# A change to a kernel

A Trainium2 kernel in Tile. Each change is traced through the code before it is run; then its result is given, and at the end why.

## The reference

~~~python
import jax, jax.numpy as jnp
from jax import lax
import numpy as np
D_MODEL = 2048
BATCH = 1
SEQ = 256
DEPTH = 2
CTX_LEN = 256
GRID_W = 64
D_MIX = D_MODEL
HEAD_DIM = 128
ATTN_W = D_MIX // 2
N_HEADS = ATTN_W // HEAD_DIM
N_KV_HEADS = 2
GQA_GROUP = N_HEADS // N_KV_HEADS
KV_W = N_KV_HEADS * HEAD_DIM
POOL_W = D_MIX // 4
POOL_WINDOWS = (2, 4, 8, 16)
POOL_GROUPS = len(POOL_WINDOWS)
POOL_GC = POOL_W // POOL_GROUPS
FOURIER_W = D_MIX - ATTN_W - POOL_W
FOURIER_GROUPS = 4
FOURIER_GC = FOURIER_W // FOURIER_GROUPS
OFF_Q = 0
OFF_K = OFF_Q + ATTN_W
OFF_V = OFF_K + KV_W
OFF_POOL = OFF_V + KV_W
OFF_FOURIER = OFF_POOL + POOL_W
OFF_GATE = OFF_FOURIER + FOURIER_W
IN_W = OFF_GATE + D_MIX
Q_BLOCK = 128
ROPE_THETA = 10000.0
AXIS_ROT = HEAD_DIM // 2
EPS = 1e-6
kernel_name = "hybrid_gqa_pool_fourier_prefix_dit"
def rmsnorm(x, g):
    xf = x.astype(jnp.float32)
    y = xf * lax.rsqrt(jnp.mean(xf * xf, axis=-1, keepdims=True) + EPS)
    return (y * g.astype(jnp.float32)).astype(x.dtype)
def axial_rope_tables(n):
    rows_count = n // GRID_W
    row = jnp.broadcast_to(jnp.arange(rows_count, dtype=jnp.float32)[:, None], (rows_count, GRID_W)).reshape(-1)
    col = jnp.broadcast_to(jnp.arange(GRID_W, dtype=jnp.float32)[None, :], (rows_count, GRID_W)).reshape(-1)
    inv = ROPE_THETA ** (-jnp.arange(0, AXIS_ROT, 2, dtype=jnp.float32) / AXIS_ROT)
    ang = jnp.stack([row[:, None] * inv, col[:, None] * inv], axis=1)
    return jnp.cos(ang), jnp.sin(ang)
def apply_axial_rope(x, cos, sin):
    B, N, H, _ = x.shape
    xr = x.astype(jnp.float32).reshape(B, N, H, 2, 2, AXIS_ROT // 2)
    x1, x2 = xr[..., 0, :], xr[..., 1, :]
    c = cos[None, :, None]
    s = sin[None, :, None]
    out = jnp.stack([x1 * c - x2 * s, x2 * c + x1 * s], axis=-2)
    return out.reshape(B, N, H, HEAD_DIM).astype(x.dtype)
def attend(qg, keys, vals):
    s = jnp.einsum('bqkgd,bskd->bkgqs', qg, keys, preferred_element_type=jnp.float32) * (HEAD_DIM ** -0.5)
    p = jax.nn.softmax(s, axis=-1).astype(vals.dtype)
    return jnp.einsum('bkgqs,bskd->bqkgd', p, vals)
def latent_attention(q, k, v, kc, vc):
    B, N = q.shape[:2]
    keys = jnp.concatenate([kc, k], axis=1)
    vals = jnp.concatenate([vc, v], axis=1)
    nb = N // Q_BLOCK
    qb = q.reshape(B, nb, Q_BLOCK, N_KV_HEADS, GQA_GROUP, HEAD_DIM).transpose(1, 0, 2, 3, 4, 5)
    o = lax.map(lambda qi: attend(qi, keys, vals), qb)
    return o.transpose(1, 0, 2, 3, 4, 5).reshape(B, N, ATTN_W)
def context_attention(qc, kc, vc):
    B, C = qc.shape[:2]
    qg = qc.reshape(B, C, N_KV_HEADS, GQA_GROUP, HEAD_DIM)
    return attend(qg, kc, vc).reshape(B, C, ATTN_W)
def multiscale_pool(u, pool_w, pool_scale):
    B, N, _ = u.shape
    uf = u.astype(jnp.float32).reshape(B, N, POOL_GROUPS, POOL_GC)
    cs = jnp.concatenate([jnp.zeros((B, 1, POOL_GROUPS, POOL_GC), jnp.float32), jnp.cumsum(uf, axis=1)], axis=1)
    t = jnp.arange(N, dtype=jnp.int32)
    outs = []
    for gi, win in enumerate(POOL_WINDOWS):
        lo = jnp.clip(t - win // 2, 0, N - 1)
        hi = jnp.clip(t + (win - win // 2) - 1, 0, N - 1)
        cnt = (hi - lo + 1).astype(jnp.float32)
        csg = cs[:, :, gi]
        win_sum = jnp.take(csg, hi + 1, axis=1) - jnp.take(csg, lo, axis=1)
        outs.append(win_sum / cnt[None, :, None] - uf[:, :, gi])
    pooled = jnp.stack(outs, axis=2).astype(u.dtype)
    y = jnp.einsum('bngc,gcd->bngd', pooled, pool_w).reshape(B, N, POOL_W)
    return y * pool_scale
def fourier_mix(u, fourier_w):
    B, N, _ = u.shape
    uf = u.astype(jnp.float32).reshape(B, N, FOURIER_GROUPS, FOURIER_GC)
    f = jnp.fft.fft2(uf, axes=(1, 3), norm='ortho').real.astype(u.dtype)
    return jnp.einsum('bngc,gcd->bngd', f, fourier_w).reshape(B, N, FOURIER_W)
def split_proj(p):
    return (p[..., OFF_Q:OFF_K], p[..., OFF_K:OFF_V], p[..., OFF_V:OFF_POOL],
            p[..., OFF_POOL:OFF_FOURIER], p[..., OFF_FOURIER:OFF_GATE], p[..., OFF_GATE:])
def merge_branches(att, u_pool, u_four, g, pool_w, pool_scale, fourier_w, w_out):
    mixed = jnp.concatenate([att, multiscale_pool(u_pool, pool_w, pool_scale), fourier_mix(u_four, fourier_w)], axis=-1)
    return (mixed * jax.nn.silu(g)) @ w_out
def setup_inputs(seed: int = 0) -> dict:
    key = jax.random.key(seed)
    ks = jax.random.split(key, 20)
    f32 = jnp.float32
    nrm = lambda k, shape: jax.random.normal(k, shape, f32)
    return {
        "x": nrm(ks[0], (BATCH, SEQ, D_MODEL)),
        "c": nrm(ks[1], (BATCH, D_MODEL)),
        "ctx": nrm(ks[2], (BATCH, CTX_LEN, D_MODEL)),
        "c_ctx": nrm(ks[3], (D_MODEL,)),
        "ada_w": nrm(ks[4], (DEPTH, D_MODEL, 3 * D_MODEL)) * (0.5 * D_MODEL ** -0.5),
        "ada_b": nrm(ks[5], (DEPTH, 3 * D_MODEL)) * 0.01,
        "norm_g": 1.0 + 0.02 * nrm(ks[6], (DEPTH, D_MODEL)),
        "w_in": nrm(ks[7], (DEPTH, D_MODEL, IN_W)) * (D_MODEL ** -0.5),
        "q_norm_g": 1.0 + 0.02 * nrm(ks[8], (DEPTH, HEAD_DIM)),
        "k_norm_g": 1.0 + 0.02 * nrm(ks[9], (DEPTH, HEAD_DIM)),
        "pool_w": nrm(ks[10], (DEPTH, POOL_GROUPS, POOL_GC, POOL_GC)) * (POOL_GC ** -0.5),
        "pool_scale": 1.0 + 0.02 * nrm(ks[11], (DEPTH, POOL_W)),
        "fourier_w": nrm(ks[12], (DEPTH, FOURIER_GROUPS, FOURIER_GC, FOURIER_GC)) * (FOURIER_GC ** -0.5),
        "w_out": nrm(ks[13], (DEPTH, D_MIX, D_MODEL)) * (D_MIX ** -0.5),
        "final_norm_g": 1.0 + 0.02 * nrm(ks[14], (D_MODEL,)),
    }
def reference(x, c, ctx, c_ctx, ada_w, ada_b, norm_g, w_in, q_norm_g, k_norm_g,
              pool_w, pool_scale, fourier_w, w_out, final_norm_g):
    B, N, _ = x.shape
    C = ctx.shape[1]
    cos, sin = axial_rope_tables(N)
    xc = ctx
    for l in range(DEPTH):
        last = l == DEPTH - 1
        shift, scale, gate = jnp.split(jax.nn.silu(c) @ ada_w[l] + ada_b[l], 3, axis=-1)
        shift_c, scale_c, gate_c = jnp.split(jax.nn.silu(c_ctx) @ ada_w[l] + ada_b[l], 3, axis=-1)
        h = rmsnorm(x, norm_g[l]) * (1.0 + scale[:, None]) + shift[:, None]
        hc = rmsnorm(xc, norm_g[l]) * (1.0 + scale_c) + shift_c
        if last:
            pkv = hc @ w_in[l][:, OFF_K:OFF_POOL]
            kc, vc = pkv[..., :KV_W], pkv[..., KV_W:]
        else:
            qc, kc, vc, upc, ufc, gc = split_proj(hc @ w_in[l])
        kc = rmsnorm(kc.reshape(B, C, N_KV_HEADS, HEAD_DIM), k_norm_g[l])
        vc = vc.reshape(B, C, N_KV_HEADS, HEAD_DIM)
        q, k, v, up, uf, g = split_proj(h @ w_in[l])
        q = apply_axial_rope(rmsnorm(q.reshape(B, N, N_HEADS, HEAD_DIM), q_norm_g[l]), cos, sin)
        k = apply_axial_rope(rmsnorm(k.reshape(B, N, N_KV_HEADS, HEAD_DIM), k_norm_g[l]), cos, sin)
        v = v.reshape(B, N, N_KV_HEADS, HEAD_DIM)
        att = latent_attention(q, k, v, kc, vc)
        out = merge_branches(att, up, uf, g, pool_w[l], pool_scale[l], fourier_w[l], w_out[l])
        x_new = x + gate[:, None] * out
        if not last:
            qc = rmsnorm(qc.reshape(B, C, N_HEADS, HEAD_DIM), q_norm_g[l])
            attc = context_attention(qc, kc, vc)
            outc = merge_branches(attc, upc, ufc, gc, pool_w[l], pool_scale[l], fourier_w[l], w_out[l])
            xc = xc + gate_c * outc
        x = x_new
    return rmsnorm(x, final_norm_g)
_drawn_inputs = setup_inputs
def setup_inputs(seed=0):
    import zlib
    import numpy as np
    out = dict(_drawn_inputs(seed))
    spreads = {}
    factors = {'ctx': 5.366,
     'ada_b': 8.0,
     'norm_g': 8.0,
     'q_norm_g': 8.0,
     'k_norm_g': 8.0,
     'pool_scale': 8.0,
     'final_norm_g': 2.787}
    for name, (base, spread) in spreads.items():
        noise = np.random.default_rng([zlib.crc32(name.encode()), seed]).standard_normal(out[name].shape)
        drawn = base * np.exp(spread * noise) if base else spread * noise
        out[name] = __import__('jax').numpy.asarray(drawn.astype(out[name].dtype))
    for name, factor in factors.items():
        out[name] = (out[name] * factor).astype(out[name].dtype)
    return out
~~~

## The kernel

This version passes the check below. Parts that the changes do not touch are left out, as marked.

~~~python
import math
from contextlib import ExitStack
import numpy as np
import concourse.bacc as bacc
import concourse.bass as bass
import concourse.tile as tile
from concourse import mybir
from concourse._compat import with_exitstack
from concourse.bass_utils import run_bass_kernel_spmd
F32 = mybir.dt.float32
F32R = mybir.dt.float32r
I32 = mybir.dt.int32
BF16 = mybir.dt.bfloat16
AF = mybir.ActivationFunctionType
ALU = mybir.AluOpType
AX = mybir.AxisListType
P = 128
D = 2048
KT = D // P
N = 256
C = 256
T = N + C
# ... lines 23 to 29 stand in the diff
    ctx: ExitStack,
    tc: tile.TileContext,
    xT: bass.AP,
    vec: bass.AP,
    cb: bass.AP,
    ada0: bass.AP,
    adar: bass.AP,
    wb: bass.AP,
    wg: bass.AP,
    wo: bass.AP,
    wgs: bass.AP,
    gqk: bass.AP,
    pw: bass.AP,
    fw: bass.AP,
    rope: bass.AP,
    band: bass.AP,
    icnt: bass.AP,
    dft: bass.AP,
    cc: bass.AP,
    sel: bass.AP,
    ident: bass.AP,
    out: bass.AP,
):
    nc = tc.nc
    V, S, G, PE = nc.vector, nc.scalar, nc.gpsimd, nc.tensor
    const = ctx.enter_context(tc.tile_pool(name="const", bufs=1))
    hp = ctx.enter_context(tc.tile_pool(name="hp", bufs=1))
    ap_ = ctx.enter_context(tc.tile_pool(name="ap", bufs=1))
    wp = ctx.enter_context(tc.tile_pool(name="wp", bufs=3))
    t2p = ctx.enter_context(tc.tile_pool(name="t2p", bufs=9))
    sp = ctx.enter_context(tc.tile_pool(name="sp", bufs=4))
    mm = ctx.enter_context(tc.tile_pool(name="mm", bufs=4, space=bass.MemoryType.PSUM))
    sm = ctx.enter_context(tc.tile_pool(name="sm", bufs=4, space=bass.MemoryType.PSUM))
    late = {}
    count = [0]
    def name(s):
        count[0] += 1
        return f"{s}_{count[0]}"
    def t2(s, shape=(P, 512), dt=F32):
        return t2p.tile(list(shape), dt, tag="t2", name=name(s))
    def mmt():
        return mm.tile([P, 512], F32, tag="mm", name=name("mm"))
    def smt():
        return sm.tile([P, 512], F32, tag="sm", name=name("sm"))
    vt = const.tile([P, VW], F32, name="vt")
    nc.sync.dma_start(vt, vec)
    xk = []
    for g in range(4):
        a = ap_.tile([P, 4, T], F32, tag=f"A{g}", name=f"x0_{g}")
        nc.sync.dma_start(a, xT[:, 4 * g : 4 * g + 4])
        xk.append(a)
    idt = const.tile([P, P], F32, name="idt")
    nc.sync.dma_start(idt, ident)
    selt = const.tile([P, 2], F32, name="selt")
    nc.sync.dma_start(selt, sel)
    ones = const.tile([P, P], F32, name="ones")
    V.memset(ones, 1.0)
    epst = const.tile([P, 1], F32, name="epst")
    V.memset(epst, EPS)
    acc = const.tile([P, 64, 2, 2], F32, name="acc")
    V.memset(acc, 0.0)
    ab = [const.tile([P, 2, KT, 2], F32, name=f"ab{l}") for l in range(2)]
    gate = [const.tile([P, KT, 2], F32, name=f"gate{l}") for l in range(2)]
    adab = vt[:, VB : VB + 96]
    ng = vt[:, VG : VG + 32]
    fg = vt[:, VF : VF + 16]
    psc = vt[:, VS : VS + 8]
    def silu(dst, src, tmp):
        S.activation(tmp, src, AF.Tanh, scale=0.5)
# ... lines 99 to 113 stand in the diff
        for v in range(2):
            for j in range(4):
                t = t2("cbtmp")
                silu(cbt[:, v, 512 * j : 512 * j + 512], cbt[:, v, 512 * j : 512 * j + 512], t)
    def ada_units():
# ... lines 119 to 127 stand in the diff
                            junk, raw, 1.0, cbt[:, v, 1024 * h : 1024 * h + 1024],
                            op0=ALU.mult, op1=ALU.mult, accum_out=acc[:, u, h, v : v + 1],
                        )
# ... lines 131 to 143 stand in the diff
        V.tensor_add(dst, dst, adab[:, b0 : b0 + n].unsqueeze(2).to_broadcast([P, n, 2]))
    def scale_cols(dst, l):
        V.tensor_scalar(dst, dst, 1.0, None, op0=ALU.add)
        V.tensor_mul(dst, dst, ng[:, l * KT : (l + 1) * KT].unsqueeze(2).to_broadcast([P, KT, 2]))
    def rstd_row(ss, r):
        S.activation(r, ss, AF.Sqrt, bias=epst, scale=1.0 / D)
        V.reciprocal(r, r)
        return r
    def rsqrt_small(ss, n, final):
        v = sp.tile([P, n], F32, tag="nv", name=name("nv"))
        V.tensor_scalar(v, ss, 1.0 / P, EPS, op0=ALU.mult, op1=ALU.add)
        y = sp.tile([P, n], F32, tag="ny", name=name("ny"))
        t = sp.tile([P, n], F32, tag="nt", name=name("nt"))
        yi, vi = y.bitcast(I32), v.bitcast(I32)
        V.tensor_scalar(yi, vi, 1, None, op0=ALU.logical_shift_right)
        V.tensor_scalar(yi, yi, -1, 0x5F3759DF, op0=ALU.mult, op1=ALU.add)
        for i in range(3):
            f = final if i == 2 else 1.0
            V.scalar_tensor_tensor(t, v, -0.5 * f, y, op0=ALU.mult, op1=ALU.mult)
            V.tensor_mul(t, t, y)
            V.scalar_tensor_tensor(y, t, 1.5 * f, y, op0=ALU.add, op1=ALU.mult)
        return y
    class H:
        def __init__(self, nt, tag):
            self.hi = [hp.tile([P, nt], F32R, tag=f"hh{k}", name=name(tag + "h")) for k in range(KT)]
            self.lo = [hp.tile([P, nt], F32R, tag=f"hl{k}", name=name(tag + "l")) for k in range(KT)]
    def make_h(h, k, x, rstd, l, vs=(0, 1)):
        xn = t2("xn", (P, T))
        al = slice(vs[0] * N, vs[-1] * N + N)
        V.tensor_mul(xn[:, al], x[:, al], rstd[:, al])
        for v in vs:
            c = slice(v * N, v * N + N)
            V.tensor_scalar(xn[:, c], xn[:, c], ab[l][:, 1, k, v : v + 1], ab[l][:, 0, k, v : v + 1], op0=ALU.mult, op1=ALU.add)
        split(xn[:, al], h.hi[k][:, al], h.lo[k][:, al])
    def b_piece(h, accs, kk, hi, lo):
        for tt, a in enumerate(accs):
            c = slice(tt * P, tt * P + P)
            for j in range(2):
                k = 2 * kk + j
                PE.matmul(a, h.hi[k][:, c], hi[:, j], start=(k == 0), stop=False)
                PE.matmul(a, h.hi[k][:, c], lo[:, j], start=False, stop=False)
                PE.matmul(a, h.lo[k][:, c], hi[:, j], start=False, stop=(k == KT - 1))
    def b_chunk(l, ch, h, ntt, nfill):
        accs = [mmt() for _ in range(ntt)]
        for kk in range(8):
            hi, lo = wpiece(wb[l, ch, kk], (P, 2, 512))
            b_piece(h, accs, kk, hi, lo)
            fill(nfill)
        return accs
    def a_tile(w, h, order, nt, nfill):
        a = mmt()
        for half in range(2):
            hi, lo = wpiece(w[half], (P, 8, P))
            for j in range(8):
                k = order[half * 8 + j]
                st, en = half == 0 and j == 0, half == 1 and j == 7
                PE.matmul(a[:, :nt], hi[:, j], h.hi[k][:, :nt], start=st, stop=False)
                PE.matmul(a[:, :nt], hi[:, j], h.lo[k][:, :nt], start=False, stop=False)
                PE.matmul(a[:, :nt], lo[:, j], h.hi[k][:, :nt], start=False, stop=en)
            fill(nfill)
        return a
    def evac_tok(accs, ntt, ncol=512):
        hi = late["q8"].tile([P, 4, 512], F32R, tag="q8", name=name("uh"))
        lo = late["q8"].tile([P, 4, 512], F32R, tag="q8", name=name("ul"))
        for tt in range(ntt):
            split(accs[tt], hi[:, tt], lo[:, tt])
        return hi, lo
    def mm3(o, ah, al, bh, bl, start=True, stop=True):
        PE.matmul(o, ah, bh, start=start, stop=False)
        PE.matmul(o, ah, bl, start=False, stop=False)
        PE.matmul(o, al, bh, start=False, stop=stop)
    def pool_branch(l, u, mixed, off, nst):
        nt = nst * N
        pwt = t2("pw", (P, 4, P))
        nc.sync.dma_start(pwt, pw[l])
        for g in range(4):
# ... lines 220 to 237 left out
            for s in range(nst):
                V.scalar_tensor_tensor(
                    mixed[2][:, g, off + s * N : off + s * N + N], y[:, s * N : s * N + N], psc[:, l * 4 + g : l * 4 + g + 1], it,
                    op0=ALU.mult, op1=ALU.mult,
                )
    def f4(s, shape):
        return late["f4"].tile(list(shape), F32R, tag="f4", name=name(s))
    def fourier_branch(l, u, mixed, off, nst):
        nt = nst * N
        fwt = t2("fw", (P, 512))
        nc.sync.dma_start(fwt, fw[l])
        cct = t2("cct", (P, 2, P))
        nc.sync.dma_start(cct, cc)
        dr = wp.tile([P, 2, 512], F32, tag="raw", name=name("dft"))
        nc.sync.dma_start(dr, dft)
        dh, dl = f4("dh", (P, 2, 512)), f4("dl", (P, 2, 512))
        split(dr, dh, dl)
        fh, fl = f4("fh", (P, 2, 512)), f4("fl", (P, 2, 512))
        for i in range(2):
            f = smt()
            PE.matmul(f, cct[:, i], fwt, start=True, stop=True)
            fs = 1.0 / math.sqrt(N * P)
            S.activation(fh[:, i], f, AF.Copy, scale=fs)
            V.scalar_tensor_tensor(fl[:, i], f, fs, fh[:, i].bitcast(F32), op0=ALU.mult, op1=ALU.subtract)
        for g in range(4):
            c = slice(g * P, g * P + P)
            y = smt()
            for s in range(nst):
                z = smt()
                for mt in range(2):
                    mm3(z, u[0][:, 2 * s + mt, c], u[1][:, 2 * s + mt, c], dh[:, mt], dl[:, mt], mt == 0, mt == 1)
                zh, zl = t2("zh", (P, 512), F32R), t2("zl", (P, 512), F32R)
                split(z, zh, zl)
                for i in range(2):
                    ci = slice(i * N, i * N + N)
                    mm3(y[:, s * N : s * N + N], fh[:, i, c], fl[:, i, c], zh[:, ci], zl[:, ci], i == 0, i == 1)
            S.copy(mixed[3][:, g, off : off + nt], y[:, :nt])
    def rope_tables(l):
        gt = t2("gqk", (P, 4, P))
        nc.sync.dma_start(gt, gqk[l])
        rt = t2("rope", (P, 2, 2, P))
        nc.sync.dma_start(rt, rope)
        gc = const.tile([P, 2, P], F32, tag="gc", name=name("gc"))
        V.tensor_copy(gc, gt[:, 0:4:2])
        tabs = []
        for w in range(2):
            tb = const.tile([P, 2, 2, P], F32, tag=f"tab{w}", name=name("tab"))
            for i in range(2):
# ... lines 286 to 320 stand in the diff
            r = t2("raw")
# ... lines 322 to 344 stand in the diff
                tp = smt()
                for h in range(4):
                    PE.transpose(tp[:, h * P : h * P + P], ps[h][:, i * P : i * P + P], idt)
                ph, pl = t2("pth", (P, 512), F32R), t2("ptl", (P, 512), F32R)
                split(tp, ph, pl)
# ... lines 350 to 355 stand in the diff
        if l == 0:
            mixed = [None] * 4
            for g in range(4):
                mixed[g] = ap_.tile([P, 4, T], F32, tag=f"A{g}", name=name("mix"))
        else:
            mixed = xs
# ... lines 362 to 367 stand in the diff
            mx = mixed[m // 4][:, m % 4, off : off + nt]
# ... lines 369 to 377 stand in the diff
        for tt, a in enumerate(accs):
            r = t2("kraw", (P, 256))
# ... lines 380 to 406 stand in the diff
        if l == 0:
            xs = [None] * 4
            for g in (2, 3, 0, 1):
                xs[g] = ap_.tile([P, 4, T], F32, tag=f"A{g}", name=name("x1"))
                nc.sync.dma_start(xs[g], xT[:, 4 * g : 4 * g + 4])
        fill_to(32 if l == 0 else 128)
# ... lines 413 to 418 stand in the diff
                x = xs[k // 4][:, k % 4, s * N : s * N + N]
                V.scalar_tensor_tensor(x, a[:, s * N - n0 : s * N - n0 + N], gate[l][:, k, s : s + 1], x, op0=ALU.mult, op1=ALU.add)
            x = xs[k // 4][:, k % 4, n0:n1]
            sq = t2("sq", (P, nt))[:, n0:n1]
            S.activation(sq, x, AF.Square)
            if k == 0:
                V.tensor_copy(accv[:, n0:n1], sq)
            elif k < KT - 1:
                V.tensor_add(accv[:, n0:n1], accv[:, n0:n1], sq)
            else:
                ss = smt()[:, : n1 - n0]
                PE.matmul(ss, ones, accv[:, n0:n1], start=True, stop=False)
                PE.matmul(ss, ones, sq, start=False, stop=True)
                rstd_row(ss, rstd[:, n0:n1])
# ... lines 433 to 439 stand in the diff
            for s in range(2):
                a = mmt()
                c = slice(s * N, s * N + N)
                for half, (hi, lo) in enumerate(ws):
                    for j in range(8):
                        kk = korder[half * 8 + j]
                        mm3(a[:, :N], hi[:, j], lo[:, j], m.hi[kk][:, c], m.lo[kk][:, c], half + j == 0, half * 8 + j == 15)
                finish(k, a, (s,))
        return xs, rstd
    def gate_evac(a, nt):
        th = t2("th", (P, nt))
        S.activation(th, a[:, :nt], AF.Tanh, scale=0.5)
        V.scalar_tensor_tensor(th, th, 1.0, a[:, :nt], op0=ALU.add, op1=ALU.mult)
        return th
    h0 = H(T, "h")
    NE = 3
    def startup():
        st = tc.tile_pool(name="st", bufs=8)
        with st as st:
            cs = st.tile([P, KT, 32], F32, tag="cs", bufs=1, name="cs")
            V.memset(cs, 0.0)
            ctmp = st.tile([P, 2 * KT], F32, tag="ctmp", bufs=1, name="ctmp")
            cv = vt[:, VC : VC + 2 * KT]
            S.activation(ctmp, cv, AF.Tanh, scale=0.5)
            V.tensor_scalar(ctmp, ctmp, 1.0, 0.5, op0=ALU.add, op1=ALU.mult)
            V.tensor_mul(cs[:, :, 0:2], ctmp.rearrange("p (k v) -> p k v", v=2), cv.rearrange("p (k v) -> p k v", v=2))
            rstd = st.tile([P, T], F32, tag="rstd", bufs=1, name="rstd0")
            ss = smt()
            for k in range(KT):
                sq = t2("sq")
                S.activation(sq, xk[k // 4][:, k % 4], AF.Square)
                PE.matmul(ss, ones, sq, start=k == 0, stop=k == KT - 1)
# ... lines 472 to 511 stand in the diff
        cbp = ctx.enter_context(tc.tile_pool(name="cbp", bufs=1))
        late["cbt"] = cbp.tile([P, 2, D], F32, name="cbt")
        load_cb()
        return accs, early
    xs, rstd = layer(0, h0, None, startup)
    fill_to(96)
    ada_cols(ab[1][:, 0], 16, 48)
# ... lines 519 to 532 stand in the diff
    band = np.zeros((4, P, 2, N), np.float32)
    icnt = np.zeros((4, P, N), np.float32)
    for gi, win in enumerate(WINDOWS):
        lo = np.clip(t - win // 2, 0, N - 1)
        hi = np.clip(t + (win - win // 2) - 1, 0, N - 1)
        cnt = hi - lo + 1
        m = ((t[:, None] >= lo[None]) & (t[:, None] <= hi[None])).astype(np.float32)
        m[t, t] -= cnt
        band[gi] = m.reshape(2, P, N).transpose(1, 0, 2)
        icnt[gi] = (1.0 / cnt)[None]
    ang = 2 * np.pi * (np.outer(t, t) % N) / N
    d = np.concatenate([np.cos(ang), np.sin(ang)], 1).astype(np.float32)
    dft = d.reshape(2, P, 512).transpose(1, 0, 2)
    e = np.arange(P)
    an = 2 * np.pi * (np.outer(e, e) % P) / P
    cc = np.stack([np.cos(an), -np.sin(an)], 1).astype(np.float32)
    f4 = np.float32
    inv = (f4(10000.0) ** (-np.arange(0, 64, 2, dtype=f4) / f4(64))).astype(f4)
    row = (t // 64).astype(f4)
    col = (t % 64).astype(f4)
    ag = np.stack([row[:, None] * inv, col[:, None] * inv], 1).astype(f8)
    c4 = np.stack([np.cos(ag), np.cos(ag)], 2).reshape(N, P)
    s4 = np.stack([-np.sin(ag), np.sin(ag)], 2).reshape(N, P)
    rope = np.stack([c4, s4]).astype(f4).reshape(2, 2, P, P).transpose(2, 0, 1, 3)
    sel = np.zeros((P, 2), f4)
    sel[0::32, 0] = 1
    sel[1::32, 1] = 1
    return dict(rope=rope, band=band, icnt=icnt, dft=dft, cc=cc, sel=sel, ident=np.eye(P, dtype=f4))
def _layout(x, c, ctx, c_ctx, ada_w, ada_b, norm_g, w_in, q_norm_g, k_norm_g, pool_w, pool_scale, fourier_w, w_out, final_norm_g):
    x, c, ctx, c_ctx, ada_w, ada_b, norm_g, w_in, q_norm_g, k_norm_g, pool_w, pool_scale, fourier_w, w_out, final_norm_g = (
        np.asarray(a) for a in (x, c, ctx, c_ctx, ada_w, ada_b, norm_g, w_in, q_norm_g, k_norm_g, pool_w, pool_scale, fourier_w, w_out, final_norm_g)
    )
    def cols(a):
        return a.reshape(-1, P).T
    t = {}
    t["xT"] = np.concatenate([x[0], ctx[0]], 0).T.reshape(KT, P, T).transpose(1, 0, 2)
    cv = np.stack([c[0], c_ctx], 0)
    t["vec"] = np.concatenate(
# ... lines 571 to 578 stand in the diff
    t["wb"] = wb.reshape(2, 8, 2, P, 5, 512).transpose(0, 4, 1, 3, 2, 5)
    t["wg"] = w_in[:, :, 2560:].reshape(2, 2, 8, P, KT, P).transpose(0, 4, 1, 3, 2, 5)
    t["wgs"] = w_in[0, :, 2560 + 1024 : 2560 + 1024 + 384].reshape(8, 2, P, 384).transpose(0, 2, 1, 3)
    wo = np.concatenate([w_out[:, 1024:], w_out[:, :1024]], 1)
    t["wo"] = wo.reshape(2, 2, 8, P, KT, P).transpose(0, 4, 1, 3, 2, 5)
    def sw(g):
        return g.reshape(2, 2, 2, 32)[:, :, ::-1].reshape(2, P)
    gq = np.stack([q_norm_g, sw(q_norm_g), k_norm_g, sw(k_norm_g)], 1)
    t["gqk"] = np.broadcast_to(gq[:, None], (2, P, 4, P))
    t["pw"] = pool_w.transpose(0, 2, 1, 3)
    t["fw"] = fourier_w.transpose(0, 2, 1, 3).reshape(2, P, 512)
    t.update(_tables())
    return {n: np.ascontiguousarray(a) for n, a in t.items()}
_NAMES = ["xT", "vec", "cb", "ada0", "adar", "wb", "wg", "wo", "wgs", "gqk", "pw", "fw", "rope", "band", "icnt", "dft", "cc", "sel", "ident"]
def kernel(**inputs):
    arrays = _layout(**inputs)
    nc = bacc.Bacc("TRN2", target_bir_lowering=False, num_devices=1, dynamic_dma_scratch_size=1024)
    feeds, args = {}, {}
    for n in _NAMES:
        a = arrays[n]
        feeds[f"in_{n}"] = a
        args[n] = nc.dram_tensor(f"in_{n}", a.shape, mybir.dt.from_np(a.dtype), kind="ExternalInput").ap()
    args["out"] = nc.dram_tensor("out_0", (P, KT, N), F32, kind="ExternalOutput").ap()
# ... lines 602 to 605 left out
    return np.ascontiguousarray(y.transpose(2, 1, 0)).reshape(1, N, D)
~~~

## The check

Each version is built for the chip and then run in the instruction-level simulator with its race detector on. The run must end, and the outputs must be finite and agree with the reference within bounds. A version can fail by a data race, a semaphore race, a deadlock, NaN or inf, wrong values, a read of memory that it has not written, or a refusal by the build. The simulator fills memory that was never written with NaN and refuses most reads of bytes that still belong to an earlier tile. Tile gives a tile its slot at its first write; tiles of one tag take their slots in the order in which the code first writes them, while other ready work may be reordered; a deadlock over slots is found when the kernel is built.

## Change 1, to the kernel above

~~~diff
--- before.py
+++ after.py
@@ -23,7 +23,9 @@
 NH = 8
 EPS = 1e-6
 WINDOWS = (2, 4, 8, 16)
-LOW = -400
+AHEAD = 300
+GROUPS = (1, 1, 2, 2, 2, 2, 2, 2, 1, 1)
+FILL = ((1, 1, 0, 2, 1), (0, 0, 0, 1, 0))
 VB, VG, VF, VS, VC, VW = 0, 96, 128, 144, 152, 184
 @with_exitstack
 def backbone(
@@ -99,15 +101,18 @@
         V.tensor_scalar(tmp, tmp, 1.0, 0.5, op0=ALU.add, op1=ALU.mult)
         V.tensor_mul(dst, tmp, src)
     def split(src, hi, lo):
-        S.copy(hi, src)
+        i = S.copy(hi, src)
         V.tensor_sub(lo, src, hi.bitcast(F32))
+        return i
     def wpiece(ap, shape):
-        raw = wp.tile(list(shape), F32, tag="raw", name=name("raw"))
-        nc.sync.dma_start(raw, ap)
-        hi = wp.tile(list(shape), F32R, tag="whi", name=name("whi"))
-        lo = wp.tile(list(shape), F32R, tag="wlo", name=name("wlo"))
-        split(raw, hi, lo)
+        with tc.high_priority(offset=AHEAD):
+            raw = wp.tile(list(shape), F32, tag="raw", name=name("raw"))
+            nc.sync.dma_start(raw, ap)
+            hi = wp.tile(list(shape), F32R, tag="whi", name=name("whi"))
+            lo = wp.tile(list(shape), F32R, tag="wlo", name=name("wlo"))
+            pace[0] = split(raw, hi, lo)
         return hi, lo
+    pace = [None]
     def load_cb():
         cbt = late["cbt"]
         nc.sync.dma_start(cbt, cb)
@@ -119,9 +124,12 @@
         for u in range(64):
             for h in range(2):
                 rp, cbt = late["rp"], late["cbt"]
-                with tc.high_priority(offset=LOW):
+                if True:
                     raw = rp.tile([P, 1024], F32, tag="araw", name=name("araw"))
-                    nc.sync.dma_start(raw, adar[u, h])
+                    d = nc.sync.dma_start(raw, adar[u, h])
+                    tc.add_manual_dep(
+                        d.ins, pace[0].ins.name, mybir.DependencyInfo(mybir.DependencyClass.Sync, mybir.DependencyReason.DATA)
+                    )
                     for v in range(2 if u < 48 else 1):
                         junk = rp.tile([P, 1024], BF16, tag="ajunk", bufs=1, name=name("ajunk"))
                         V.scalar_tensor_tensor(
@@ -131,13 +139,17 @@
                 yield u
     ada = ada_units()
     done = [0]
+    owed = [0.0]
     def fill(n=1):
-        for _ in range(n):
+        owed[0] += n
+        while owed[0] >= 1 and done[0] < 128:
+            owed[0] -= 1
             if next(ada, None) is not None:
                 done[0] += 1
     def fill_to(n):
         while done[0] < n:
             fill()
+        owed[0] = 0.0
     def ada_cols(dst, u0, b0):
         n = KT
         V.tensor_add(dst, acc[:, u0 : u0 + n, 0, :], acc[:, u0 : u0 + n, 1, :])
@@ -286,35 +298,30 @@
                 V.tensor_mul(tb[:, i], rt[:, i], gt[:, 2 * w + i].unsqueeze(1).to_broadcast([P, 2, P]))
             tabs.append(tb)
         return gc, tabs
-    def norm_rope(raws, nh, col, tabs, w, final):
-        ntt = len(raws)
-        ss = sp.tile([P, ntt, nh], F32, tag="ss", name=name("ss"))
+    def head_rstd(raws, nh, final):
+        ss = sp.tile([P, len(raws), nh], F32, tag="ss", name=name("ss"))
         for i, (tt, r) in enumerate(raws):
             sq = t2("sq", (P, nh, P))
-            S.activation(sq, r[:, col : col + nh * P].rearrange("p (h d) -> p h d", d=P), AF.Square)
+            S.activation(sq, r.rearrange("p (h d) -> p h d", d=P), AF.Square)
             V.tensor_reduce(ss[:, i], sq, axis=AX.X, op=ALU.add)
-        y = rsqrt_small(ss.rearrange("p a b -> p (a b)"), ntt * nh, final)
+        return rsqrt_small(ss.rearrange("p a b -> p (a b)"), len(raws) * nh, final)
+    def rope_one(tt, r, nh, tabs, w):
         gc, tb = tabs[0], tabs[1][w]
-        for i, (tt, r) in enumerate(raws):
-            qn = t2("qn", (P, nh, P))
-            V.tensor_mul(
-                qn, r[:, col : col + nh * P].rearrange("p (h d) -> p h d", d=P),
-                y[:, i * nh : i * nh + nh].unsqueeze(2).to_broadcast([P, nh, P]),
-            )
-            qo = t2("qo", (P, nh, P))
-            if tt >= 2:
-                V.tensor_mul(qo, qn, gc[:, w].unsqueeze(1).to_broadcast([P, nh, P]))
-            else:
-                tm = t2("tm", (P, nh, P))
-                V.tensor_mul(qo, qn, tb[:, 0, tt].unsqueeze(1).to_broadcast([P, nh, P]))
-                for hf in range(2):
-                    shp = dict(a=2, b=2)
-                    src = qn.rearrange("p h (a b c) -> p h a b c", **shp)[:, :, :, 1 - hf]
-                    dst = tm.rearrange("p h (a b c) -> p h a b c", **shp)[:, :, :, hf]
-                    tab = tb[:, 1, tt].rearrange("p (a b c) -> p a b c", **shp)[:, :, hf].unsqueeze(1).to_broadcast([P, nh, 2, 32])
-                    V.tensor_mul(dst, src, tab)
-                V.tensor_add(qo, qo, tm)
-            yield tt, qo
+        qn = r.rearrange("p (h d) -> p h d", d=P)
+        qo = t2("qo", (P, nh, P))
+        if tt >= 2:
+            V.tensor_mul(qo, qn, gc[:, w].unsqueeze(1).to_broadcast([P, nh, P]))
+            return qo
+        tm = t2("tm", (P, nh, P))
+        V.tensor_mul(qo, qn, tb[:, 0, tt].unsqueeze(1).to_broadcast([P, nh, P]))
+        shp = dict(a=2, b=2)
+        for hf in range(2):
+            src = qn.rearrange("p h (a b c) -> p h a b c", **shp)[:, :, :, 1 - hf]
+            dst = tm.rearrange("p h (a b c) -> p h a b c", **shp)[:, :, :, hf]
+            tab = tb[:, 1, tt].rearrange("p (a b c) -> p a b c", **shp)[:, :, hf].unsqueeze(1).to_broadcast([P, nh, 2, 32])
+            V.tensor_mul(dst, src, tab)
+        V.tensor_add(qo, qo, tm)
+        return qo
     def evac_raw(accs):
         res = []
         for tt, a in enumerate(accs):
@@ -322,23 +329,27 @@
             S.copy(r, a)
             res.append((tt, r))
         return res
-    def attention(g, qT, kT, vv, mixed, off, ntt):
+    def attention(g, qT, rq, kT, vv, mixed, off, ntt):
         for qt in range(ntt):
             kts = range(4) if qt < 2 else range(2, 4)
             k0, nk = kts[0] * P, len(kts) * P
             c = slice(qt * P, qt * P + P)
             ck = slice(k0, k0 + nk)
             cg = slice(g * P, g * P + P)
-            ps = []
+            ps, ss = [], []
+            nm = sp.tile([P, 3, 4], F32, tag="nm", name=name("nm"))
             for h in range(4):
                 s = smt()
                 mm3(s[:, :nk], qT[0][:, h, c], qT[1][:, h, c], kT[0][:, g, ck], kT[1][:, g, ck])
-                nm = sp.tile([P, 2], F32, tag="nm", bufs=8, name=name("nm"))
-                V.tensor_reduce(nm[:, 0:1], s[:, :nk], axis=AX.X, op=ALU.max, negate=True)
+                V.tensor_reduce(nm[:, 0, h : h + 1], s[:, :nk], axis=AX.X, op=ALU.max, negate=True)
+                V.tensor_mul(nm[:, 1, h : h + 1], nm[:, 0, h : h + 1], rq[:, 4 * qt + h : 4 * qt + h + 1])
                 p = t2("p")
-                S.activation(p[:, :nk], s[:, :nk], AF.Exp, bias=nm[:, 0:1], accum_out=nm[:, 1:2])
-                V.reciprocal(nm[:, 1:2], nm[:, 1:2])
-                V.tensor_scalar(p[:, :nk], p[:, :nk], nm[:, 1:2], None, op0=ALU.mult)
+                S.activation(
+                    p[:, :nk], s[:, :nk], AF.Exp, bias=nm[:, 1, h : h + 1], scale=rq[:, 4 * qt + h : 4 * qt + h + 1],
+                    accum_out=nm[:, 2, h : h + 1],
+                )
+                V.reciprocal(nm[:, 2, h : h + 1], nm[:, 2, h : h + 1])
+                V.tensor_scalar(p[:, :nk], p[:, :nk], nm[:, 2, h : h + 1], None, op0=ALU.mult)
                 ps.append(p)
             o = smt()
             for i, kt in enumerate(kts):
@@ -350,6 +361,7 @@
                 mm3(o, vv[0][:, kt, cg], vv[1][:, kt, cg], ph, pl, i == 0, i == len(kts) - 1)
             S.copy(mixed[g][:, :, off + qt * P : off + qt * P + P], o.rearrange("p (h n) -> p h n", h=4))
     def layer(l, h, xs, chunk0):
+        make_ctx = late.get('make_ctx')
         nst = 2 if l == 0 else 1
         nt, ntt = nst * N, 2 * nst
         off = 0 if l == 0 else N
@@ -362,6 +374,8 @@
         accs, early = chunk0()
         tabs = rope_tables(l)
         u = evac_tok(accs, ntt)
+        if l == 1:
+            make_ctx()
         eg = {m: gate_evac(a, nt) for m, a in early.items()}
         pool_branch(l, u, mixed, off, nst)
         def gated(m, th):
@@ -369,9 +383,9 @@
             V.scalar_tensor_tensor(mx, mx, 0.5, th, op0=ALU.mult, op1=ALU.mult)
         for m, th in eg.items():
             gated(m, th)
-        u = evac_tok(b_chunk(l, 1, h, ntt, 1), ntt)
+        u = evac_tok(b_chunk(l, 1, h, ntt, FILL[l][0]), ntt)
         fourier_branch(l, u, mixed, off, nst)
-        accs = b_chunk(l, 2, h, 4, 1)
+        accs = b_chunk(l, 2, h, 4, FILL[l][1])
         kT = f4("kh", (P, 2, T)), f4("kl", (P, 2, T))
         vv = f4("vh", (P, 4, 2 * P)), f4("vl", (P, 4, 2 * P))
         kraw = []
@@ -380,27 +394,33 @@
             S.copy(r, a[:, 0:256])
             kraw.append((tt, r))
             split(a[:, 256:512], vv[0][:, tt], vv[1][:, tt])
-        for tt, ko in norm_rope(kraw, 2, 0, tabs, 1, 1.0):
+        yk = head_rstd(kraw, 2, 1.0)
+        for tt, r in kraw:
+            rv = r.rearrange("p (h d) -> p h d", d=P)
+            V.tensor_mul(rv, rv, yk[:, 2 * tt : 2 * tt + 2].unsqueeze(2).to_broadcast([P, 2, P]))
+            ko = rope_one(tt, r, 2, tabs, 1)
             tp = smt()
             for hh in range(2):
                 PE.transpose(tp[:, hh * P : hh * P + P], ko[:, hh], idt)
             c = slice(tt * P, tt * P + P)
             split(tp[:, : 2 * P].rearrange("p (h n) -> p h n", h=2), kT[0][:, :, c], kT[1][:, :, c])
         for g in range(2):
-            accs = b_chunk(l, 3 + g, h, ntt, 1)
+            accs = b_chunk(l, 3 + g, h, ntt, FILL[l][2])
             qraw = evac_raw(accs)
             qT = [late["q8"].tile([P, 4, T], F32R, tag="q8", name=name("qT")) for _ in range(2)]
-            for tt, qo in norm_rope(qraw, 4, 0, tabs, 0, P ** -0.5):
+            rq = head_rstd(qraw, 4, P ** -0.5)
+            for tt, r in qraw:
+                qo = rope_one(tt, r, 4, tabs, 0)
                 tp = smt()
                 for hh in range(4):
                     PE.transpose(tp[:, hh * P : hh * P + P], qo[:, hh], idt)
                 c = slice(tt * P, tt * P + P)
                 split(tp.rearrange("p (h n) -> p h n", h=4), qT[0][:, :, c], qT[1][:, :, c])
-            attention(g, qT, kT, vv, mixed, off, ntt)
+            attention(g, qT, rq, kT, vv, mixed, off, ntt)
         korder = list(range(8, 16)) + list(range(8))
         for m in korder:
             if m not in eg:
-                gated(m, gate_evac(a_tile(wg[l, m], h, list(range(KT)), nt, 1), nt))
+                gated(m, gate_evac(a_tile(wg[l, m], h, list(range(KT)), nt, FILL[l][3]), nt))
         m = H(nt, "m")
         for k in korder:
             split(mixed[k // 4][:, k % 4, off : off + nt], m.hi[k], m.lo[k])
@@ -413,6 +433,8 @@
         ada_cols(gate[l], 0 if l == 0 else 48, l * 48 + 32)
         accv = const.tile([P, nt], F32, tag="accv", name=name("accv"))
         rstd = const.tile([P, nt], F32, tag="rstd", name=name("rstd"))
+        dum = sp.tile([P, 1], F32, tag="dum", name=name("dum"))
+        S.activation(dum, epst, AF.Sqrt)
         def finish(k, a, ss_):
             n0, n1 = ss_[0] * N, ss_[-1] * N + N
             for s in ss_:
@@ -433,7 +455,7 @@
             if l == 1:
                 S.activation(x, x, AF.Copy, scale=fg[:, k : k + 1])
         for k in range(KT - nst + 1):
-            finish(k, a_tile(wo[l, k], m, korder, nt, 1), range(nst))
+            finish(k, a_tile(wo[l, k], m, korder, nt, FILL[l][4]), range(nst))
         if l == 0:
             k = KT - 1
             ws = [wpiece(wo[l, k, half], (P, 8, P)) for half in range(2)]
@@ -472,40 +494,72 @@
             rstd_row(ss, rstd)
             accs = [mmt() for _ in range(4)]
             early = {8 + i: smt() for i in range(NE)}
-            for j in range(8):
-                a = smt()
-                for kk in range(8):
-                    raw = st.tile([P, 2, 512], F32, tag="a0", name=name("a0"))
-                    nc.sync.dma_start(raw, ada0[j, kk])
-                    for i in range(2):
-                        k = 2 * kk + i
-                        g = k % 4
-                        PE.matmul(a[32 * g : 32 * g + 32], cs[:, k], raw[:, i], start=k < 4, stop=k >= 12, tile_position=(0, 32 * g))
-                ev = t2("ev")
-                S.copy(ev, a)
-                for q in range(4):
-                    PE.matmul(a[:, 2 * q : 2 * q + 2], ev[:, q * P : q * P + P], selt, start=True, stop=True)
-                for w in range(2):
-                    dst = ab[0][:, w, 2 * j : 2 * j + 2]
-                    b0 = w * KT + 2 * j
-                    V.tensor_add(
-                        dst, a[:, 4 * w : 4 * w + 4].rearrange("p (k v) -> p k v", v=2),
-                        adab[:, b0 : b0 + 2].unsqueeze(2).to_broadcast([P, 2, 2]),
-                    )
-                    if w == 1:
-                        V.tensor_scalar(dst, dst, 1.0, None, op0=ALU.add)
-                        V.tensor_mul(dst, dst, ng[:, 2 * j : 2 * j + 2].unsqueeze(2).to_broadcast([P, 2, 2]))
-                for i in range(2):
-                    k = 2 * j + i
-                    make_h(h0, k, xk[k // 4][:, k % 4], rstd, 0)
-                hi, lo = wpiece(wb[0, 0, j], (P, 2, 512))
-                b_piece(h0, accs, j, hi, lo)
-                hi, lo = wpiece(wgs[j], (P, 2, NE * P))
-                for i in range(2):
-                    k = 2 * j + i
-                    for e in range(NE):
-                        c = slice(e * P, e * P + P)
-                        mm3(early[8 + e], hi[:, i, c], lo[:, i, c], h0.hi[k], h0.lo[k], k == 0, k == KT - 1)
+            backlog = []
+            def work(n):
+                for _ in range(min(n, len(backlog))):
+                    o, lt, r, s0, s1 = backlog.pop(0)
+                    PE.matmul(o, lt, r, start=s0, stop=s1)
+            def queue(k0, gs):
+                wh, wl = [], []
+                for i in range(gs):
+                    k = k0 + i
+                    if i % 2 == 0:
+                        b = wpiece(wb[0, 0, k // 2], (P, 2, 512)) if gs == 2 else wpiece(wb[0, 0, k // 2, :, k % 2 : k % 2 + 1], (P, 1, 512))
+                        e = wpiece(wgs[k // 2], (P, 2, NE * P)) if gs == 2 else wpiece(wgs[k // 2, :, k % 2 : k % 2 + 1], (P, 1, NE * P))
+                    hh, hl = h0.hi[k], h0.lo[k]
+                    s0, s1 = k == 0, k == KT - 1
+                    for t, a in enumerate(accs):
+                        c = slice(t * P, t * P + P)
+                        for n_, (x_, w_) in enumerate(((hh, b[0]), (hh, b[1]), (hl, b[0]))):
+                            backlog.append((a, x_[:, c], w_[:, i], s0 and n_ == 0, s1 and n_ == 2))
+                    for t in range(NE):
+                        c = slice(t * P, t * P + P)
+                        for n_, (x_, w_) in enumerate(((hh, e[0]), (hl, e[0]), (hh, e[1]))):
+                            backlog.append((early[8 + t], w_[:, i, c], x_, s0 and n_ == 0, s1 and n_ == 2))
+            pi = 0
+            k0 = 0
+            prev = None
+            with tc.manual_schedule(engines={mybir.EngineType.PE}):
+                for j, gs in enumerate(GROUPS):
+                    a = smt()
+                    w_ = 256 * gs
+                    npc = 4 * gs
+                    kp = KT // npc
+                    for kk in range(npc):
+                        raw = st.tile([P, kp, w_], F32, tag="a0", name=name("a0"))
+                        nc.sync.dma_start(raw, ada0[pi].rearrange("p (k n) -> p k n", k=kp))
+                        pi += 1
+                        if kk == npc // 2 and prev is not None:
+                            queue(*prev)
+                        for i in range(kp):
+                            k = kk * kp + i
+                            g = k % 4
+                            PE.matmul(a[32 * g : 32 * g + 32, :w_], cs[:, k], raw[:, i], start=k < 4, stop=k >= 12, tile_position=(0, 32 * g))
+                        work(-(-len(backlog) // (npc - kk + npc // 2 - 1 if kk >= npc // 2 else npc // 2 - kk)) if backlog else 0)
+                    ev = t2("ev")
+                    S.copy(ev[:, :w_], a[:, :w_])
+                    work(4)
+                    for q in range(2 * gs):
+                        PE.matmul(a[:, 2 * q : 2 * q + 2], ev[:, q * P : q * P + P], selt, start=True, stop=True)
+                    work(4)
+                    for w in range(2):
+                        dst = ab[0][:, w, k0 : k0 + gs]
+                        b0 = w * KT + k0
+                        V.tensor_add(
+                            dst, a[:, 2 * gs * w : 2 * gs * w + 2 * gs].rearrange("p (k v) -> p k v", v=2),
+                            adab[:, b0 : b0 + gs].unsqueeze(2).to_broadcast([P, gs, 2]),
+                        )
+                        if w == 1:
+                            V.tensor_scalar(dst, dst, 1.0, None, op0=ALU.add)
+                            V.tensor_mul(dst, dst, ng[:, k0 : k0 + gs].unsqueeze(2).to_broadcast([P, gs, 2]))
+                    for i in range(gs):
+                        k = k0 + i
+                        make_h(h0, k, xk[k // 4][:, k % 4], rstd, 0)
+                    prev = (k0, gs)
+                    k0 += gs
+                work(len(backlog))
+                queue(*prev)
+                work(len(backlog))
         late["q8"] = ctx.enter_context(tc.tile_pool(name="q8p", bufs=2))
         late["f4"] = ctx.enter_context(tc.tile_pool(name="f4p", bufs=4))
         late["rp"] = ctx.enter_context(tc.tile_pool(name="rp", bufs=2))
@@ -519,14 +573,19 @@
     ada_cols(ab[1][:, 1], 32, 64)
     scale_cols(ab[1][:, 1], 1)
     h1 = H(T, "h")
-    for v in range(2):
+    for k in range(KT):
+        make_h(h1, k, xs[k // 4][:, k % 4], rstd, 1, (0,))
+    x1, rstd1 = xs, rstd
+    def make_ctx():
         for k in range(KT):
-            make_h(h1, k, xs[k // 4][:, k % 4], rstd, 1, (v,))
-    xs, rstd = layer(1, h1, xs, lambda: (b_chunk(1, 0, h1, 2, 1), {}))
+            make_h(h1, k, x1[k // 4][:, k % 4], rstd1, 1, (1,))
+    late["make_ctx"] = make_ctx
+    xs, rstd = layer(1, h1, xs, lambda: (b_chunk(1, 0, h1, 2, 0), {}))
     for g in range(4):
-        o = xs[g][:, :, :N]
-        V.tensor_mul(o, o, rstd.unsqueeze(1).to_broadcast([P, 4, N]))
-        nc.sync.dma_start(out[:, 4 * g : 4 * g + 4], o)
+        for j in range(4):
+            o = xs[g][:, j, :N]
+            (G if j == 3 else V).tensor_mul(o, o, rstd)
+        nc.sync.dma_start(out[:, 4 * g : 4 * g + 4], xs[g][:, :, :N])
 def _tables():
     f8 = np.float64
     t = np.arange(N)
@@ -571,8 +630,13 @@
         [cols(ada_b), cols(norm_g), cols(final_norm_g), cols(pool_scale), cv.reshape(2, KT, P).transpose(2, 1, 0).reshape(P, 2 * KT)], 1
     )
     t["cb"] = np.broadcast_to(cv[None], (P, 2, D))
-    a0 = ada_w[0, :, : 2 * D].reshape(8, 2, P, 2, 8, 256)
-    t["ada0"] = a0.transpose(4, 0, 2, 1, 3, 5).reshape(8, 8, P, 2, 512)
+    ps, k0 = [], 0
+    for gs in GROUPS:
+        c = slice(k0 * P, (k0 + gs) * P)
+        a0 = np.concatenate([ada_w[0, :, :D][:, c], ada_w[0, :, D : 2 * D][:, c]], 1)
+        ps.append(a0.reshape(4 * gs, KT // (4 * gs), P, 256 * gs).transpose(0, 2, 1, 3).reshape(4 * gs, P, 1024))
+        k0 += gs
+    t["ada0"] = np.concatenate(ps, 0)
     ar = np.concatenate([ada_w[0, :, 2 * D :], ada_w[1]], 1)
     t["adar"] = ar.reshape(2, 1024, 64, P).transpose(2, 0, 3, 1)
     wb = np.concatenate([w_in[:, :, 1536:2560], w_in[:, :, 1024:1536], w_in[:, :, 0:1024]], 2)
~~~

### Trace

1. Hunks in the diff's order.
- Constants: `LOW` goes; `AHEAD`, `GROUPS` and `FILL` arrive.
- `split` returns its copy. `wpiece` (tags raw/whi/wlo, 3 slots) gains priority and sets `pace[0]`.
- `ada_units`: low priority is replaced by a manual dependency on the `araw` load.
- `fill`/`fill_to`: an `owed` counter.
- `norm_rope` becomes `head_rstd` and `rope_one` (tags ss, nv, ny, nt, t2).
- `attention`: `rq` as exp scale, `nm` now [P,3,4] with 4 slots.
- `layer`: `make_ctx`, `FILL` rates, separate k normalisation, a `dum` Sqrt.
- `startup`: variable groups, a matmul backlog, PE in manual order (sm, mm, a0, wp).
- Tail: h1's context half deferred; output scaling split over V and G.
- Host: `ada0` relaid.

2. Host layout against device pieces. `GROUPS` sums to 4·1 + 6·2 = 16 = KT. Pieces: 4·4 + 6·8 = 64, and `pi` rises to 64. For gs=1, `kp` is 4 and `w_` 256; for gs=2, 2 and 512: 1024 floats either way, the row of `ada0[pi]`. Host `.transpose(0, 2, 1, 3)` gives (piece, p, k, n), which `"p (k n) -> p k n"` undoes. Columns are gs shift blocks, then gs scale blocks; selector q writes `a[:, 2*q : 2*q+2]`, and w reads from `2*gs*w`. For gs=1, w=1 that is columns 2:4, block q=1, the scale. The layout agrees.

3. Group accumulation. `k = kk * kp + i` covers 0..15; `start=k < 4` starts each of the four quadrants g = k % 4 once, and k 12..15 stop them. The PSUM page of the Trainium skill puts the clear at bank × written quadrant, so the four starts do not clear one another. `ev[:, :w_]` is then copied over all 128 partitions, and q stays below 2·gs, so no unwritten column of `ev` is read. The selector matmuls overwrite `a` after that copy has read it, a WAR Tile tracks; each is a complete group, so a bit clear by the next loses no sum.

4. Does the backlog order the sums? Group 0 (k=0) is queued in group 1 at kk=2: 4·3 + 3·3 = 21 entries. Divisor 4−2+2−1 = 3 pops 7; at kk=3, 14/2 pops 7; after `ev`, 4 and then the last 3. Middle trip, gs=2: 42 entries at kk=4, divisors 7, 6, 5, 4, then two pops of 4, then the next group's kk=0..3 with divisors 4..1, so kk=3 empties it. Entry to gs=1 (group 8, npc=4) has divisors 2 and 1, empty before kk=2. At the end `work(len(backlog))`, `queue(15,1)`, `work` issue k=15 last. `s0` falls only on k=0, the first entry for each bank, and `s1` only on k=15. Every `h0` half is written by `make_h` before `prev` is set, hence before queueing.

5. Weight pieces. `wb[0, 0, k // 2, :, k % 2 : k % 2 + 1]` is [P,1,512] and `wgs[k // 2, :, ...]` is [P,1,384]; for gs=1 only i=0 indexes them. The gs=2 groups start at 2, 4, .., 12, so k%2 equals i. Could 3 whi slots lock up? Each queue takes two; the next takes the third and then one of the old two, and by step 4 all old readers already stand earlier in PE order. No later instruction has to release them.

6. sm has 4 slots. Three `early` tiles are made before `a`, but the slot comes at first write. First writes run ss, a0, a1, early8 (entry 12), early9 (15), early10 (18), then a2. When the early tiles start, ss was read by `rstd_row` and a0 by the V adds. a2 then needs a1's slot, whose last reads are V adds that depend only on selector matmuls already issued. Three early plus one `a` is exactly four; no cycle. mm holds four accs, all its slots, and nothing else asks for one in startup.

7. Manual dependency: is `pace[0]` set, and which way does the edge run? `fill` first runs after startup, whose `wpiece` calls have set it. The edge starts at the load and names an earlier copy, matching the described use where an edge goes to an earlier instruction from the later one. The copy needs only its raw load and earlier copies, subtractions and matmuls, so no circle through `araw`. The call drops `reason=`; whether that argument is optional is not printed.

8. Counts. Layer 0: chunks 1 and 2 give 16, q chunks 0, the 13 remaining gates at rate 2 for two halves 52: 68, above the 32 that `gate[0]` needs. Fifteen `wo` tiles give 30 more, 98, above 96. Layer 1 adds up to 32, capped by `done[0] < 128`; `fill_to(128)` completes any rest. Every `ada_cols` read follows its units.

9. k and q paths. `head_rstd` orders results (tile, head), so `yk[:, 2*tt : 2*tt+2]` and `rq[:, 4*qt + h]` index correctly. The k row is normalised in place after its squares were read. For q the per-token factor commutes with gain and rotation, so raw `qo` may be transposed and `rq` applied as the exp scale. Partition = query in `s`, so a [P,1] pointer fits; the ScalarE page of the Trainium skill computes func(scale·in + bias). Bias is −max·rq and rq is positive, so the exponent stays near or below 0. `final` = P**-0.5 still enters once. t2 peaks at four raw + qo + tm = 6 of 9.

10. `nm` and `rq` lifetimes. `nm` is written before each read: plane 0, plane 1, plane 2 by `accum_out`, then reciprocal. One tile per qt, 4 slots, all uses inside that qt. `rq` sits in an ny slot; the next ny comes with the second g, after this attention, with 4 slots.

11. Deferred context half: does anything read h1 columns 256:512, or overwrite x1's, too soon? In layer 1 chunk 0 has two accs, columns 0:256, half v=0. `make_ctx()` runs before `pool_branch` writes `mixed` = xs at off = 256, and before `b_chunk(l, 2, h, 4, ...)` reads four token tiles. `rstd1` occupies the single `rstd` slot, and layer 1's `rstd` is first written in `finish`, long after. `make_h` writes and splits only `al`, so the other half of `xn` is never read.

12. Remaining pieces. `dum` reads `epst`, set by memset; it is never read itself. `G.tensor_mul(o, o, rstd)` has [P,256] SBUF operands only, so the GpSimd bar on PSUM is not met. The output DMA follows all four products of its group. sp growth is some hundred bytes at most; a0 tiles stay 4 KiB.

13. Weighing. No step found a fault. The riskiest new access is the backlog in manual PE order with sm exactly full; it closes because `if kk == npc // 2 and prev is not None:` meets an emptied backlog and the early tiles are first written once ss and a0 are already read. What stays open is the builder's handling of the manual dependency. The forecast is a pass.

Verdict before the run: it passes the check (chance of passing: 83 in 100).

### Result

The version passed the check.

## Why change 1 passed

A near version gave wrong values:

~~~text
output 0 (1, 256, 2048): relative error 1.408e-01 (under 2e-2 is asked for); farthest at (0, 55, 331): -6.7371087074279785 for -0.8967379331588745
~~~

From that version to this one:

~~~diff
--- before.py
+++ after.py
@@ -375,4 +375,6 @@
         tabs = rope_tables(l)
         u = evac_tok(accs, ntt)
+        if l == 1:
+            make_ctx()
         eg = {m: gate_evac(a, nt) for m, a in early.items()}
         pool_branch(l, u, mixed, off, nst)
@@ -383,6 +385,4 @@
             gated(m, th)
         u = evac_tok(b_chunk(l, 1, h, ntt, FILL[l][0]), ntt)
-        if l == 1:
-            make_ctx()
         fourier_branch(l, u, mixed, off, nst)
         accs = b_chunk(l, 2, h, 4, FILL[l][1])
~~~

In layer 1 the code takes `mixed = xs`, with `off` = 256, so the branch outputs are written over the context columns of x1. `pool_branch` writes `mixed[2][:, g, off + s * N : off + s * N + N]`: columns 256:512 of `xs[2]`, the context activations for k = 8 to 11. The deferred `make_ctx()` reads those same columns through `x1[k // 4][:, k % 4]` to build the context half of `h1`.

The line that keeps it right is the `make_ctx()` call placed after `u = evac_tok(accs, ntt)` and before `pool_branch(l, u, mixed, off, nst)`. Before change 1, both halves of `h1` were made before `layer(1, ...)` was entered.

The near version called it after `pool_branch`. Tile keeps program order between conflicting accesses to a shared tile, so the read faithfully got pool outputs in place of x1. Four of the sixteen k slices of the context half were wrong, and chunk 2 turned them into wrong context keys and values. Everything stays finite and ordered, which likely explains why the message reports only a relative error of 1.408e-01. The other end is safe too: `b_chunk(l, 2, h, 4, FILL[l][1])`, the first reader of the context half, follows either place.

The rule comes from the code: read x1 before its columns are reused.

On a chip. No chip run of this version is shown, and a pass in the simulator leaves that open.

The trace in hindsight. The forecast was right. Step 11 decided it: "`make_ctx()` runs before `pool_branch` writes `mixed` = xs at off = 256" is exactly the order the near version broke.

The recount agrees: 64 pieces, 21 and 42 backlog entries, 68 and then 98 fills. Step 13 ranked the PE backlog as the riskiest place; the near run shows a failure at the `make_ctx` order, which step 11 had closed.

Step 7 left the builder's view of the manual dependency open, including the missing `reason=`. The pass settles that this call builds and runs in the simulator.

To carry over. When a read is deferred into a later layer whose outputs reuse the same tile, find the first write to those columns and check that the deferred read comes before it in program order; Tile orders the accesses as written and will not report a stale source.
